# A change to a kernel

A Trainium2 kernel in Tile. Each change is traced through the code before it is run; then its result is given, and at the end why.

## The inputs

From the reference program:

~~~python
D_MODEL = 1024
BATCH = 1
SEQ = 1024
DEPTH = 2
DEC_BATCH = 8
DEC_SEQ = 16
PAST_LEN = 256
CHUNK = 64
HEAD_DIM = 64
N_HEADS_A = 8
BAND_CHUNKS = 8
BAND_PAST = BAND_CHUNKS * CHUNK
MAX_REL = 128
N_HEADS_B = 4
WIDTH_A = N_HEADS_A * HEAD_DIM
WIDTH_B = N_HEADS_B * 2 * HEAD_DIM
ATTN_IN = 3 * WIDTH_A + 3 * WIDTH_B
ATTN_OUT = WIDTH_A + WIDTH_B
CONV_WIDTH = 3
D_FF = -(-8 * D_MODEL // (3 * 256)) * 256
ROPE_THETA = 10000.0
EPS = 1e-6
Q_BLOCK = 128
NEG = -1e30
N_ATTN_LAYERS = (DEPTH + 1) // 2
N_CONV_LAYERS = DEPTH // 2
kernel_name = "chunk_stream_hybrid_band_diff_conv"
_drawn_inputs = setup_inputs
def setup_inputs(seed: int = 0) -> dict:
    key = jax.random.key(seed)
    ks = jax.random.split(key, 32)
    f = jnp.float32
    a_past = min(BAND_PAST, PAST_LEN)
    nrm = lambda k, shape, scale: jax.random.normal(k, shape, f) * scale
    return {
        'x_prompt': nrm(ks[0], (BATCH, SEQ, D_MODEL), 1.0),
        'x_sample': nrm(ks[1], (DEC_BATCH, DEC_SEQ, D_MODEL), 1.0),
        'cache_a_k': nrm(ks[2], (N_ATTN_LAYERS, DEC_BATCH, a_past, N_HEADS_A, HEAD_DIM), 1.0),
        'cache_a_v': nrm(ks[3], (N_ATTN_LAYERS, DEC_BATCH, a_past, N_HEADS_A, HEAD_DIM), 1.0),
        'cache_b_k': nrm(ks[4], (N_ATTN_LAYERS, DEC_BATCH, PAST_LEN, N_HEADS_B, 2, HEAD_DIM), 1.0),
        'cache_b_v': nrm(ks[5], (N_ATTN_LAYERS, DEC_BATCH, PAST_LEN, N_HEADS_B, 2 * HEAD_DIM), 1.0),
        'state_conv': nrm(ks[6], (N_CONV_LAYERS, DEC_BATCH, CONV_WIDTH - 1, D_MODEL), 1.0),
        'norm_mix': 1.0 + nrm(ks[7], (DEPTH, D_MODEL), 0.02),
        'norm_ffn': 1.0 + nrm(ks[8], (DEPTH, D_MODEL), 0.02),
        'norm_final': 1.0 + nrm(ks[9], (D_MODEL,), 0.02),
        'w_attn_in': nrm(ks[10], (N_ATTN_LAYERS, D_MODEL, ATTN_IN), D_MODEL ** -0.5),
        'w_attn_out': nrm(ks[11], (N_ATTN_LAYERS, ATTN_OUT, D_MODEL), ATTN_OUT ** -0.5),
        'rel_bias': nrm(ks[12], (N_ATTN_LAYERS, N_HEADS_A, 2 * MAX_REL + 1), 0.1),
        'lambda_q1': nrm(ks[13], (N_ATTN_LAYERS, HEAD_DIM), 0.1),
        'lambda_k1': nrm(ks[14], (N_ATTN_LAYERS, HEAD_DIM), 0.1),
        'lambda_q2': nrm(ks[15], (N_ATTN_LAYERS, HEAD_DIM), 0.1),
        'lambda_k2': nrm(ks[16], (N_ATTN_LAYERS, HEAD_DIM), 0.1),
        'subln_g': 1.0 + nrm(ks[17], (N_ATTN_LAYERS, 2 * HEAD_DIM), 0.02),
        'w_conv_in': nrm(ks[18], (N_CONV_LAYERS, D_MODEL, 3 * D_MODEL), D_MODEL ** -0.5),
        'conv_w': nrm(ks[19], (N_CONV_LAYERS, CONV_WIDTH, D_MODEL), CONV_WIDTH ** -0.5),
        'w_conv_out': nrm(ks[20], (N_CONV_LAYERS, D_MODEL, D_MODEL), D_MODEL ** -0.5),
        'w_ffn_gate': nrm(ks[21], (DEPTH, D_MODEL, D_FF), D_MODEL ** -0.5),
        'w_ffn_up': nrm(ks[22], (DEPTH, D_MODEL, D_FF), D_MODEL ** -0.5),
        'w_ffn_down': nrm(ks[23], (DEPTH, D_FF, D_MODEL), D_FF ** -0.5),
    }
def setup_inputs(seed=0):
    import zlib
    import numpy as np
    out = dict(_drawn_inputs(seed))
    spreads = {}
    factors = {'norm_ffn': 2.728, 'norm_final': 2.846, 'rel_bias': 7.019, 'subln_g': 3.652}
    for name, (base, spread) in spreads.items():
        noise = np.random.default_rng([zlib.crc32(name.encode()), seed]).standard_normal(out[name].shape)
        drawn = base * np.exp(spread * noise) if base else spread * noise
        out[name] = __import__('jax').numpy.asarray(drawn.astype(out[name].dtype))
    for name, factor in factors.items():
        out[name] = (out[name] * factor).astype(out[name].dtype)
    return out
~~~

## The kernel

This version passes the check below. Parts that the changes do not touch are left out, as marked.

~~~python
import heapq
import math
from contextlib import ExitStack
import numpy as np
import concourse.bass as bass
import concourse.tile as tile
from concourse import mybir
from concourse.masks import make_identity
F32 = mybir.dt.float32
F32R = mybir.dt.float32r
I32 = mybir.dt.int32
AF = mybir.ActivationFunctionType
ALU = mybir.AluOpType
DRAM = bass.MemoryType.DRAM
PSUM = bass.MemoryType.PSUM
P = 128
D = 1024
SEQ = 1024
DB, DS = 8, 16
NS = DB * DS
T = SEQ + NS
NB = 3
BLK = T // NB
KT = D // P
FF = 2816
FT = FF // P
PAST = 256
HD = 64
NHA, NHB = 8, 4
EPS = 1e-6
NEG = -1e30
LAM_INIT = 0.8 - 0.6 * math.exp(-0.0)
NY = 8
CHUNK = 4
PACE = 4.25
LAG = 8
TURN = 6
RBUFS = {"st": 6, "k": 2, "q": 2, "v": 4, "pT": 2, "ot": 2, "kc": 1, "vc": 1, "se": 3, "os": 2, "ks": 1, "qbd": 2, "vn": 1,
         "smask": 1, "bmask": 1, "rb": 3}
GBUFS = ({"bias": 2, "sb": 1, "e": 9}, {"tab": 2, "e": 5})
class Loom:
    def __init__(self):
        self.now, self.n, self.heap = 0, 0, []
    def spawn(self, gen, wait=0):
        self.n += 1
        heapq.heappush(self.heap, (self.now + wait, self.n, gen))
    def step(self):
        self.now += 1
        while self.heap and self.heap[0][0] <= self.now:
            at, n, gen = heapq.heappop(self.heap)
            wait = next(gen, None)
            if wait is not None:
                heapq.heappush(self.heap, (at + wait, n, gen))
    def drain(self):
        while self.heap:
            self.step()
class Banks:
    def __init__(self, tc, name, bufs):
        self.tc, self.name, self.bufs = tc, name, bufs
    def __enter__(self):
        self.stack = ExitStack().__enter__()
        self.pools = {t: self.stack.enter_context(self.tc.tile_pool(name=f"{self.name}{t}", bufs=n, space=PSUM, reuse_waits="tile")) for t, n in self.bufs.items()}
        return self
    def __exit__(self, *a):
        return self.stack.__exit__(*a)
    def tile(self, shape, dt, tag, name):
        return self.pools[tag].tile(shape, dt, tag=tag, name=name)
class K:
    def __init__(self, ctx, tc, i, o):
        self.tc, self.nc, self.i, self.o = tc, tc.nc, i, o
        self.ctx = ctx
        pool = lambda name, bufs, **kw: ctx.enter_context(tc.tile_pool(name=name, bufs=bufs, **kw))
        self.cp = pool("const", 1)
        self.tp = pool("tmp", 2)
        self.dp = pool("scratch", 1, space=DRAM)
        self.n = 0
        self.late = []
    def slot(self, name, shape=(P, T), dt=F32):
        self.n += 1
        return self.yp.tile(list(shape), dt, tag="y", name=f"{name}_{self.n}", bufs=NY)
    def tmp(self, name, shape, dt=F32, bufs=2):
        self.n += 1
        return self.tp.tile(list(shape), dt, tag=name, name=f"{name}_{self.n}", bufs=bufs)
    def get(self, tag, name, shape, dt=F32):
        self.n += 1
        pool, bufs = (self.rp, RBUFS[tag]) if tag in RBUFS else (self.gp, self.gbufs[tag])
        return pool.tile(list(shape), dt, tag=tag, name=f"{name}_{self.n}", bufs=bufs)
    def stage(self, name, dt=F32):
        return self.get("rb" if name == "rb" else "st", name, (P, BLK), dt)
    def early(self, name, dt=F32):
        return self.get({"sq": "ot", "ssq": "se", "diag": "pT", "rb": "rb"}[name], name, (P, BLK), dt)
    def small(self, name, dt=F32):
        self.n += 1
        return self.bp.tile([P, BLK], dt, tag=name, name=f"{name}_{self.n}", bufs=4 if name == "rb" else 2)
    def psum(self, pp, tag, shape=(P, BLK)):
        self.n += 1
        return pp.tile(list(shape), F32, tag=tag, name=f"ps_{tag}_{self.n}")
    def consts(self):
        nc, i, cp = self.nc, self.i, self.cp
        self.ident = cp.tile([P, P], F32, name="ident")
        make_identity(nc, self.ident)
        self.ones = cp.tile([P, P], F32, name="ones")
        nc.vector.memset(self.ones, 1.0)
        self.onesr = cp.tile([P, P], F32R, name="onesr")
        nc.vector.tensor_copy(self.onesr, self.ones)
        self.g = cp.tile([P, 5, KT], F32, name="gains")
        nc.sync.dma_start(self.g, i["gains"])
    def weights(self, src):
        nc = self.nc
        self.n += 1
        n = self.n
        raw = self.wp.tile([P, 8, P], F32, tag="wr", name=f"wr_{n}", bufs=2)
        nc.sync.dma_start(raw, src)
        hi = self.wp.tile([P, 8, P], F32R, tag="wh", name=f"wh_{n}", bufs=self.wbufs)
        lo = self.wp.tile([P, 8, P], F32R, tag="wl", name=f"wl_{n}", bufs=self.wbufs)
        nc.scalar.copy(hi, raw)
        nc.vector.tensor_tensor(lo, raw, hi.bitcast(F32), ALU.subtract)
        return hi, lo
    def mm3(self, ps, pairs, step=None):
        nc = self.nc
        n = len(pairs)
        for j, (wh, wl, xh, xl) in enumerate(pairs):
            nc.tensor.matmul(ps, wh, xh, start=(j == 0), stop=False)
            nc.tensor.matmul(ps, wh, xl, start=False, stop=False)
            nc.tensor.matmul(ps, wl, xh, start=False, stop=(j == n - 1))
            if step is not None:
                step()
        for late in self.late:
            late[0] -= 1
        due = [late for late in self.late if late[0] <= 0]
        self.late = [late for late in self.late if late[0] > 0]
        for late in due:
            late[1]()
    def product(self, ps, w, h, c, step=None):
        self.mm3(ps, [(w[0][:, k, :], w[1][:, k, :], h[k][0][:, c], h[k][1][:, c]) for k in range(KT)], step)
    def begin_norm(self, gi, htile, pp, tag, tmp=None, early=False):
        return {"gi": gi, "h": [None] * KT, "rb": [None] * NB, "acc": [None] * NB, "new": htile, "pp": pp, "tag": tag, "tmp": tmp or self.small, "early": early}
    def norm_tile(self, st, m, b, xb):
        nc = self.nc
        c = slice(b * BLK, (b + 1) * BLK)
        if st["new"] is not None:
            if st["h"][m] is None:
                st["h"][m] = (st["new"]("hh"), st["new"]("hl"))
            hi, lo = st["h"][m]
            gs = self.g[:, st["gi"], m:m + 1]
            if st["early"] and m % 2:
                nc.gpsimd.tensor_scalar(hi[:, c], xb, gs, 1.0, ALU.mult, ALU.mult)
            else:
                nc.scalar.activation(hi[:, c], xb, AF.Copy, scale=gs)
            nc.vector.scalar_tensor_tensor(lo[:, c], xb, gs, hi[:, c].bitcast(F32), ALU.mult, ALU.subtract)
        if not st["early"]:
            self.norm_sum(st, m, b, xb)
    def norm_sum(self, st, m, b, xb):
        nc = self.nc
        tp = st["tmp"]
        sq = tp("sq")
        nc.scalar.activation(sq, xb, AF.Square)
        if st["acc"][b] is None:
            st["acc"][b] = sq
        else:
            acc = tp("ssq")
            eng = nc.vector if (st["early"] and m % 3) or (st["new"] is None and m % 2) else nc.gpsimd
            eng.tensor_tensor(acc, st["acc"][b], sq, ALU.add)
            st["acc"][b] = acc
        if m == KT - 1:
            if st["early"]:
                self.norm_end(st, b)()
            elif b < NB - 1:
                self.late.append([3, lambda: self.late.append([5, self.norm_end(st, b)])])
            elif st["new"] is not None:
                self.late.append([1, lambda: self.late.append([2, self.norm_end(st, b)])])
            else:
                while self.late:
                    self.late.pop(0)[1]()
                self.norm_end(st, b)()
    def norm_end(self, st, b):
        tp = st["tmp"]
        ps = self.sums(st["pp"], st["tag"], st["acc"][b])
        r = self.rstd(ps[:, :3], D, *[self.tmp(t, (P, 3)) for t in "vty"])
        dg = self.diagonals(r, tp)
        def rest():
            q = self.spread(st["pp"], st["tag"], dg)
            rb = st["rb"][b] = tp("rb")
            self.nc.scalar.copy(rb, q)
            if "then" in st:
                st["then"](b, q, rb)
        return rest
    def sums(self, pp, tag, sq):
        ps = self.psum(pp, tag)
        for j in range(3):
            self.nc.tensor.matmul(ps[:, j:j + 1], sq[:, j * P:(j + 1) * P], self.ones[:, 0:1], start=True, stop=True)
        return ps
    def rstd(self, sums, width, v, t, y):
        ve = self.nc.vector
        ve.tensor_scalar(v, sums, 1.0 / width, EPS, ALU.mult, ALU.add)
        ve.tensor_scalar(t.bitcast(I32), v.bitcast(I32), 1, None, ALU.logical_shift_right)
        ve.tensor_scalar(y.bitcast(I32), t.bitcast(I32), -1.0, float(0x5F3759DF), ALU.mult, ALU.add)
        for _ in range(3):
            ve.scalar_tensor_tensor(t, y, -0.5, y, ALU.mult, ALU.mult)
            ve.tensor_tensor(t, t, v, ALU.mult)
            ve.scalar_tensor_tensor(y, t, 1.5, y, ALU.add, ALU.mult)
        return y
    def diagonals(self, r, tp):
# ... lines 204 to 208 left out
        for p in range(2):
            dg = tp("diag", F32R)
            for j in range(3):
                c, by = slice(j * P, (j + 1) * P), parts[:, p, j:j + 1].bitcast(F32)
                if p == 0:
                    nc.scalar.activation(dg[:, c], self.ident, AF.Copy, scale=by)
                else:
                    nc.gpsimd.tensor_scalar(dg[:, c], self.ident, by, 1.0, ALU.mult, ALU.mult)
            out.append(dg)
        return out
    def spread(self, pp, tag, dg):
        ps = self.psum(pp, tag)
        for p in range(2):
            self.nc.tensor.matmul(ps, self.onesr, dg[p], start=(p == 0), stop=(p == 1))
        return ps
    def accumulate(self, pp, x, y, wsrc, last=None, step=None, banks="g"):
        nc = self.nc
        nk = len(y)
        per = 8 // nk
        cut = [slice(b * BLK, (b + 1) * BLK) for b in range(NB)]
        def one(w, m, b):
            mm = m % per
            ps = self.psum(pp, banks[(m * NB + b) % len(banks)], (P, 512))[:, :BLK]
            self.mm3(ps, [(w[0][:, mm * nk + k, :], w[1][:, mm * nk + k, :], y[k][0][:, cut[b]], y[k][1][:, cut[b]]) for k in range(nk)], step)
            nc.vector.tensor_tensor(x[m][:, cut[b]], ps, x[m][:, cut[b]], ALU.add)
        if last is None:
            for mg in range(KT // per):
                w = self.weights(wsrc[mg])
                for m in range(mg * per, (mg + 1) * per):
                    for b in range(NB):
                        one(w, m, b)
        else:
            w = [self.weights(wsrc[mg]) for mg in range(KT // per)]
            for b in range(NB):
                for m in range(KT):
                    one(w[m // per], m, b)
                    last(m, b)
    def split(self, src):
        nc = self.nc
        hi = self.slot("sh", dt=F32R)
        lo = self.slot("sl", dt=F32R)
        nc.scalar.copy(hi, src)
        nc.vector.tensor_tensor(lo, src, hi.bitcast(F32), ALU.subtract)
        return hi, lo
    def lam(self):
        nc, i, cp = self.nc, self.i, self.cp
        lt = self.get("st", "lamin", (P, 4, HD))
        src = i["lam"]
        nc.sync.dma_start(lt, bass.AP(src.tensor, src.offset, [[0, P], [HD, 4], [1, HD]]))
        sm = cp.tile([P, 2], F32, name="lamsm")
        for j in range(2):
# ... lines 260 to 262 left out
        lam = cp.tile([P, 1], F32, name="lam")
# ... lines 264 to 266 left out
        pm = cp.tile([P, 2], F32, name="pm")
        nc.sync.dma_start(pm, i["parity"])
        lc = cp.tile([P, 1], F32, name="lamc")
        nc.vector.tensor_scalar(lc, pm[:, 1:2], lam, pm[:, 0:1], ALU.mult, ALU.add)
        self.lamc = lc
        sg = cp.tile([P, 1], F32, name="sublg")
        nc.sync.dma_start(sg, i["subln"])
        gs = cp.tile([P, 1], F32, name="subls")
        nc.vector.tensor_scalar(gs, sg, 1.0 - LAM_INIT, None, ALU.mult)
        self.gsub = gs
    def tables(self, rb):
        nc, i = self.nc, self.i
        t = [self.get("tab", nm, (P, T)) for nm in ("cos", "sin")]
        self.rot = []
        for b in range(NB):
            c = slice(b * BLK, (b + 1) * BLK)
            for z, nm in zip(t, ("cos", "sin")):
                nc.sync.dma_start(z[:, c], i[nm][:, c])
            nc.vector.tensor_tensor(t[0][:, c], t[0][:, c], rb[b], ALU.mult)
            nc.gpsimd.tensor_tensor(t[1][:, c], t[1][:, c], rb[b], ALU.mult)
            self.rot.append((t[0][:, c], t[1][:, c]))
    def project(self, pp, st, g, ft, loom, order, w, banks=""):
        nc, i = self.nc, self.i
        h = st["h"]
        u = {}
        tag = "e" if banks else "st"
        for n, (kind, b) in enumerate(order):
            if kind not in w:
                w[kind] = self.weights(i["w_in"][12 * g + 4 * kind + ft])
            c = slice(b * BLK, (b + 1) * BLK)
            ps = self.psum(pp, (banks + "g" * len(order))[n], (P, 512))[:, :BLK]
            self.product(ps, w[kind], h, c, loom.step)
            rb = st["rb"][b]
            z = self.get(tag, "z", (P, BLK))
            np_ = BLK if b < 2 else SEQ - 2 * BLK
            if kind == 2:
                nc.vector.tensor_tensor(z, ps, rb, ALU.mult)
                self.out_v(g, ft, b, z)
                loom.spawn(self.token_v(pp, g, u, b, z), 5)
                continue
            if g == 0:
                nc.vector.tensor_tensor(z, ps, rb, ALU.mult)
            else:
                if self.rot is None:
                    self.tables(st["rb"])
                sw = self.get(tag, "sw", (P, BLK))
                for q in range(4):
                    y = (q ^ 1) * 32
                    nc.scalar.copy(sw[q * 32:(q + 1) * 32, :], ps[y:y + 32, :])
                nc.vector.tensor_tensor(z, ps, self.rot[b][0], ALU.mult)
                nc.gpsimd.tensor_tensor(sw, sw, self.rot[b][1], ALU.mult)
                nc.gpsimd.tensor_tensor(z, z, sw, ALU.add)
            hi = self.get("st", "zh", (P, BLK), F32R)
            lo = self.get("st", "zl", (P, BLK), F32R)
            by = 0.125 if kind == 0 else 1.0
            nc.gpsimd.tensor_scalar(hi, z, by, 1.0, ALU.mult, ALU.mult)
            nc.vector.scalar_tensor_tensor(lo, z, by, hi.bitcast(F32), ALU.mult, ALU.subtract)
            pc = slice(b * BLK, b * BLK + np_)
            nc.sync.dma_start(self.qkd[kind][0][g][ft][:, pc], hi[:, :np_].bitcast(F32))
            nc.sync.dma_start(self.qkd[kind][1][g][ft][:, pc], lo[:, :np_].bitcast(F32))
            if kind == 1:
                self.out_k(g, ft, b, z, np_)
            if b == 2:
                zs = z[:, np_:]
                if kind == 1:
                    u["ks"] = self.get("ks", "ks", (P, NS))
                    nc.gpsimd.tensor_scalar(u["ks"], zs, 1.0, 1.0, ALU.mult, ALU.mult)
                else:
                    qb = self.get("qbd", "qbd", (P, DB, 2, DS))
                    nc.gpsimd.memset(qb, 0.0)
                    for half in range(2):
                        d = slice(half * HD, half * HD + HD)
# ... lines 339 to 341 left out
    def token_v(self, pp, g, u, b, z):
        pt = self.psum(pp, "t", (P, 512))
        for j in range(3):
            self.nc.tensor.transpose(pt[:, j * P:(j + 1) * P], z[:, j * P:(j + 1) * P], self.ident)
        self.split_v(g, u, b, pt)
        return
        yield
    def out_k(self, g, ft, b, z, np_):
        nc, o = self.nc, self.o
        first = SEQ - 512 if g == 0 else 0
        dst = o["akp" if g == 0 else "bkp"][ft]
        self.out_cols(dst, z, b, np_, first)
        if b == 2:
            nc.sync.dma_start(o["aks" if g == 0 else "bks"][ft], z[:, np_:])
    def out_v(self, g, ft, b, z):
        nc, o = self.nc, self.o
        first = SEQ - 512 if g == 0 else 0
        np_ = BLK if b < 2 else SEQ - 2 * BLK
        self.out_cols(o["avp" if g == 0 else "bvp"][ft], z, b, np_, first)
        if b == 2:
            nc.sync.dma_start(o["avs" if g == 0 else "bvs"][ft], z[:, np_:])
    def out_cols(self, dst, z, b, np_, first):
        a = max(first, b * BLK)
        e = b * BLK + np_
        if e > a:
            self.nc.sync.dma_start(dst[:, a - first:e - first], z[:, a - b * BLK:np_])
    def split_v(self, g, u, b, pt):
# ... lines 369 to 372 left out
        k = slice(3 * b, 3 * b + nt)
        src = pt[:, :nt * P].rearrange("p (k f) -> p k f", f=P)
        if g == 0:
            for hh in range(2):
                v = u["v"][hh]
                s = src[:, :, hh * HD:(hh + 1) * HD]
                nc.scalar.copy(v[:, k, :HD], s)
                nc.vector.tensor_tensor(v[:, k, HD:], s, v[:, k, :HD].bitcast(F32), ALU.subtract)
        else:
            vh, vl = u["v"]
            nc.scalar.copy(vh[:, k, :], src)
            nc.vector.tensor_tensor(vl[:, k, :], src, vh[:, k, :].bitcast(F32), ALU.subtract)
        if b == 2:
            u["vn"] = self.get("vn", "vn", (P, P))
            nc.scalar.copy(u["vn"], pt[:, nt * P:(nt + 1) * P])
    def load_k(self, g, h):
        nc = self.nc
        ft, rows = h // 2, slice((h % 2) * HD, (h % 2) * HD + HD)
        ks = self.get("k", "k", (P, SEQ), F32R)
        for p in range(2):
            nc.sync.dma_start(ks[p * HD:(p + 1) * HD, :].bitcast(F32), self.qkd[1][p][g][ft, rows, :])
        return ks
    def load_q(self, q, g, h, c):
        nc = self.nc
        ft, rows = h // 2, slice((h % 2) * HD, (h % 2) * HD + HD)
        for p in range(2):
            for half in range(2):
                nc.sync.dma_start(q[half * HD:(half + 1) * HD, p, :].bitcast(F32), self.qkd[0][p][g][ft, rows, c])
# ... lines 401 to 468 left out
    def split_p(self, pt, parts, zero):
        nc = self.nc
        both = self.get("pT", "pT", (P, 2, 512), F32R)
        if zero is not None:
            nc.gpsimd.memset(both[:, :, zero].bitcast(F32), 0.0)
        for c in parts:
            nc.scalar.copy(both[:, 0, c], pt[:, c])
            nc.vector.tensor_tensor(both[:, 1, c], pt[:, c], both[:, 0, c].bitcast(F32), ALU.subtract)
        return both
    def values_a(self, pp, loom, vs, tiles, ft, hh, gr):
# ... lines 479 to 481 left out
        fills = ([0], [1], [2, 3]) if gr == 0 else ([4], [3], [5], [2], [1, 6], [0, 7])
        def out(fill, pos, both, last):
            for kt in fill:
                a, z = pos[kt]
# ... lines 486 to 547 left out
    def sample(self, pp, loom, g, ft, u):
# ... lines 549 to 556 left out
        for half in range(2):
# ... lines 558 to 574 left out
            if g == 1:
                nc.vector.tensor_tensor(rc, rc, self.lamc, ALU.mult)
            nc.gpsimd.tensor_scalar(e, e, rc, 1.0, ALU.mult, ALU.mult)
            yield LAG
            pt = self.psum(pp, "t", (P, 512))[:, :3 * P].rearrange("p (k q) -> p k q", q=P)
# ... lines 580 to 582 left out
            nc.scalar.copy(eT, pt)
            wd = 32
            if g == 1:
                ev = eT.rearrange("p k (b m t) -> p k b m t", b=4, m=2)
                aT = self.get("se", "saT", (P, 3, 4, DS))
                for kt in range(3):
                    nc.vector.tensor_tensor(aT[:, kt], ev[:, kt, :, 0, :], ev[:, kt, :, 1, :], ALU.subtract)
                wd = DS
                eT = aT.rearrange("p k b t -> p k (b t)")
            yield TURN
            po = self.psum(pp, "t", (P, 512))
            kn = 0 if half == 0 else 2
            nc.tensor.matmul(po[:, :4 * wd], u["vn"], eT[:, kn, :], start=True, stop=False, skip_group_check=True)
            for b in range(4):
                c = slice(b * wd, (b + 1) * wd)
                for kt in range(2):
                    nc.tensor.matmul(po[:, c], v[:, b, kt, :], eT[:, old // P + kt, c], start=False, stop=(kt == 1), skip_group_check=True)
# ... lines 600 to 609 left out
    def subln(self, pp, h):
        nc = self.nc
        for b in range(NB):
            c = slice(b * BLK, (b + 1) * BLK)
            o = self.get("st", "ob", (P, BLK))
            nc.sync.dma_start(o, self.od[1][h][:, c])
            sq = self.get("st", "osq", (P, BLK))
            nc.scalar.activation(sq, o, AF.Square)
            yield 11
            ps = self.sums(pp, "t", sq)
            r = self.rstd(ps[:, :3], 2 * HD, *[self.tmp(t, (P, 3)) for t in "vty"])
            dg = self.diagonals(r, self.stage)
# ... lines 622 to 625 left out
    def attention(self, c):
        nc, i, tc = self.nc, self.i, self.tc
        dp = self.dp
        qk = lambda nm, w: dp.tile([4, P, w], F32, name=nm)
        self.qkd = [[[qk(f"s{kind}{p}{g}", SEQ) for g in range(2)] for p in range(2)] for kind in range(2)]
        self.od = [qk(f"o{g}", T) for g in range(2)]
        self.on = qk("on", T)
# ... lines 633 to 635 left out
        pool = lambda st_, name, **kw: st_.enter_context(tc.tile_pool(name=name, bufs=1, reuse_waits="tile", **kw))
        self.wp = pool(right, "w1", side="right")
        self.wbufs = 2
        self.rp = pool(right, "attn", side="right")
        pp = right.enter_context(Banks(tc, "ps1", {"g": 2, "s": 3, "t": 2, "v": 1}))
        group = ExitStack()
        hst = ExitStack()
        hp = pool(hst, "h1")
        def new(name):
            self.n += 1
            return hp.tile([P, T], F32R, tag="h", name=f"{name}_{self.n}", bufs=2 * KT)
        st = self.begin_norm(0, new, pp, "t", self.early, early=True)
        self.gp, self.gbufs = pool(group, "attn1", side="right"), GBUFS[1]
        w0 = {}
        for b in range(NB):
            if b < 2:
                w0[1 - b] = self.weights(i["w_in"][12 + 4 * (1 - b)])
            xs = []
            for m in range(KT):
                xb = self.get(("e", "q", "k", "v")[m % 4], "x0", (P, BLK))
                nc.sync.dma_start(xb, i["xT"][m][:, b * BLK:(b + 1) * BLK])
                self.norm_tile(st, m, b, xb)
                xs.append(xb)
            for m in range(KT):
                self.norm_sum(st, m, b, xs[m])
        self.smask = self.get("smask", "smask", (P, 512))
        nc.sync.dma_start(self.smask, i["smask"])
        self.bmask = self.get("bmask", "bmask", (P, 576))
        nc.gpsimd.memset(self.bmask, 0.0)
        nc.gpsimd.memset(self.bmask[0:HD, 512:576], NEG)
        self.lam()
        def switch():
            group.close()
            self.gp, self.gbufs = pool(group, "attn0", side="right"), GBUFS[0]
            return
            yield
        plain = [(kind, b) for kind in (1, 0, 2) for b in range(NB)]
        for g in (1, 0):
            for ft in range(4):
                order = plain
                if g == 1 and ft == 0:
                    order = [(kind, b) for b in range(NB) for kind in (1, 0)] + plain[6:]
                u = self.project(pp, st, g, ft, loom, order, w0, "ggsssv" if w0 else "")
# ... lines 679 to 691 left out
        for m in range(KT):
            x.append(xp.tile([P, T], F32, tag=f"x{m}", name=f"x_{m}"))
        self.yp = pool(c, "y")
        def heads(src, which):
            out = []
            for h in which:
                hi, lo = self.slot("oh", dt=F32R), self.slot("ol", dt=F32R)
                for b in range(NB):
                    cc = slice(b * BLK, (b + 1) * BLK)
                    t = self.get("st", "o", (P, BLK))
                    nc.sync.dma_start(t, src[h][:, cc])
                    nc.scalar.copy(hi[:, cc], t)
                    nc.vector.tensor_tensor(lo[:, cc], t, hi[:, cc].bitcast(F32), ALU.subtract)
                out.append((hi, lo))
            return out
        y0 = heads(self.on, (0, 1))
        for m in range(KT):
            nc.sync.dma_start(x[m], i["xT"][m])
        y1 = heads(self.on, (2, 3))
        self.accumulate(pp, x, y0, i["w_ao"][2], step=loom.step)
        y0 = heads(self.od[0], (0, 1))
        self.accumulate(pp, x, y1, i["w_ao"][3], step=loom.step)
        loom.drain()
        y1 = heads(self.od[0], (2, 3))
        self.accumulate(pp, x, y0, i["w_ao"][0], banks="gs")
        group.close()
        right.close()
        return x, y1
    def ffn(self, pp, li, x, st, last):
        nc, i = self.nc, self.i
        h = st["h"]
        groups = [list(range(a, min(a + CHUNK, FT))) for a in range(0, FT, CHUNK)]
        for c, fts in enumerate(groups):
            ys = []
            for f in fts:
                wg = self.weights(i["w_gu"][li, f, 0])
                wu = self.weights(i["w_gu"][li, f, 1])
                yh = self.slot("yh", dt=F32R)
                yl = self.slot("yl", dt=F32R)
                for b in range(NB):
                    cs = slice(b * BLK, (b + 1) * BLK)
                    pg = self.psum(pp, "g")
                    self.product(pg, wg, h, cs)
                    pu = self.psum(pp, "g")
                    self.product(pu, wu, h, cs)
                    rb = st["rb"][b]
                    tg = self.small("tg")
                    nc.vector.tensor_tensor(tg, pg, rb, ALU.mult)
                    nc.scalar.activation(tg, tg, AF.Silu)
                    tu = self.small("tu")
                    nc.vector.tensor_tensor(tu, pu, rb, ALU.mult)
                    nc.vector.tensor_tensor(tu, tg, tu, ALU.mult)
                    nc.scalar.copy(yh[:, cs], tu)
                    nc.vector.tensor_tensor(yl[:, cs], tu, yh[:, cs].bitcast(F32), ALU.subtract)
                ys.append((yh, yl))
            self.accumulate(pp, x, ys, i["w_down"][li][c], last if c == len(groups) - 1 else None)
    def conv(self, pp, x, st, last):
        nc, i, o = self.nc, self.i, self.o
        W = SEQ + 2
        SW = DS + 2
        h, rb = st["h"], st["rb"]
        tok = lambda z: z.rearrange("p (b t) -> p b t", t=DS)
        cuts = [slice(b * BLK, (b + 1) * BLK) for b in range(NB)]
        fts = 0
        for nk, wsrc in ((2, i["w_cout"][z]) for z in range(4)):
            ys = []
            for f in range(fts, fts + nk):
                def product(kind, b):
                    ps = self.psum(pp, "g")
                    self.product(ps, w[kind], h, cuts[b])
                    return ps
                cc = self.slot("cc")
                w = {}
                w[1] = self.weights(i["w_cin"][8 + f])
                for b in range(NB):
                    nc.vector.tensor_tensor(cc[:, cuts[b]], product(1, b), rb[b], ALU.mult)
                w[2] = self.weights(i["w_cin"][16 + f])
                xi = self.slot("xi", (P, W + DB * SW))
                xp = xi[:, :W]
                xs = xi[:, W:].rearrange("p (b t) -> p b t", t=SW)
                nc.gpsimd.memset(xp[:, 0:2], 0.0)
                nc.sync.dma_start(xs[:, :, 0:2], i["cstate"][f])
                for b in range(NB):
                    nc.vector.tensor_tensor(cc[:, cuts[b]], product(2, b), cc[:, cuts[b]], ALU.mult)
                    a = b * BLK
                    n = BLK if b < 2 else SEQ - a
                    nc.gpsimd.tensor_tensor(xp[:, 2 + a:2 + a + n], cc[:, a:a + n], rb[b][:, :n], ALU.mult)
                    if b == 2:
                        nc.gpsimd.tensor_tensor(xs[:, :, 2:], tok(cc[:, SEQ:]), tok(rb[b][:, n:]), ALU.mult)
                nc.sync.dma_start(o["cp"][f], xp[:, SEQ:SEQ + 2])
                nc.sync.dma_start(o["cs"][f], xs[:, :, DS:DS + 2])
                cv = cc
                cvs = tok(cv[:, SEQ:])
                tap = [self.cw[:, j, f:f + 1] for j in range(3)]
                nc.gpsimd.tensor_scalar(cv[:, :SEQ], xp[:, 2:], tap[2], 1.0, ALU.mult, ALU.mult)
                nc.gpsimd.tensor_scalar(cvs, xs[:, :, 2:], tap[2], 1.0, ALU.mult, ALU.mult)
                for j in (1, 0):
                    nc.vector.scalar_tensor_tensor(cv[:, :SEQ], xp[:, j:j + SEQ], tap[j], cv[:, :SEQ], ALU.mult, ALU.add)
                    nc.vector.scalar_tensor_tensor(cvs, xs[:, :, j:j + DS], tap[j], cvs, ALU.mult, ALU.add)
                for b in range(NB):
                    nc.gpsimd.tensor_tensor(cv[:, cuts[b]], cv[:, cuts[b]], rb[b], ALU.mult)
                w[0] = self.weights(i["w_cin"][f])
                for b in range(NB):
                    nc.vector.tensor_tensor(cv[:, cuts[b]], product(0, b), cv[:, cuts[b]], ALU.mult)
                ys.append(self.split(cv))
            fts += nk
            self.accumulate(pp, x, ys, wsrc, last if fts == KT else None)
    def run(self):
        nc, i, o, tc = self.nc, self.i, self.o, self.tc
        self.consts()
        c = self.ctx.enter_context(ExitStack())
        x, y = self.attention(c)
        with ExitStack() as c:
            pool = lambda name, **kw: c.enter_context(tc.tile_pool(name=name, bufs=1, side="right", reuse_waits="tile", **kw))
            self.wp = pool("w2")
            self.wbufs = 3
            self.bp = pool("blk")
            hp = pool("h2")
            pp = c.enter_context(Banks(tc, "ps2", {"g": 6, "n": 2}))
            col = lambda t, b: t[:, b * BLK:(b + 1) * BLK]
            def new(name):
                self.n += 1
                return hp.tile([P, T], F32R, tag="h", name=f"{name}_{self.n}", bufs=2 * KT)
            self.cw = self.tmp("convw", (P, 3, KT), bufs=1)
            nc.sync.dma_start(self.cw, i["convw"])
            st1 = self.begin_norm(1, new, pp, "n")
            self.accumulate(pp, x, y, i["w_ao"][1], lambda m, b: self.norm_tile(st1, m, b, col(x[m], b)))
            st2 = self.begin_norm(2, new, pp, "n")
            self.ffn(pp, 0, x, st1, lambda m, b: self.norm_tile(st2, m, b, col(x[m], b)))
            st3 = self.begin_norm(3, new, pp, "n")
            self.conv(pp, x, st2, lambda m, b: self.norm_tile(st3, m, b, col(x[m], b)))
            st4 = self.begin_norm(4, None, pp, "n")
            def final(b, q, rb):
                for m in (6, 7, 0, 1, 2, 3, 4, 5):
                    xb = col(x[m], b)
                    g = self.g[:, 4, m:m + 1]
                    if m > 5:
                        nc.gpsimd.tensor_scalar(xb, xb, g, 1.0, ALU.mult, ALU.mult)
                        nc.gpsimd.tensor_tensor(xb, xb, rb, ALU.mult)
                    else:
                        nc.vector.scalar_tensor_tensor(xb, xb, g, q, ALU.mult, ALU.mult)
                    nc.sync.dma_start(col(o["yT"][m], b), xb)
            st4["then"] = final
            last = lambda m, b: self.norm_tile(st4, m, b, col(x[m], b))
            self.ffn(pp, 1, x, st3, last)
def layouts(inp):
    a = {k: np.asarray(v) for k, v in inp.items()}
    c = np.ascontiguousarray
    cat = np.concatenate
    d = {}
    x = cat([a["x_prompt"].reshape(SEQ, D), a["x_sample"].reshape(NS, D)], 0)
    d["xT"] = c(x.T).reshape(KT, P, T)
    col = lambda v: v.reshape(KT, P).T
    d["gains"] = c(np.stack([col(a["norm_mix"][0]), col(a["norm_ffn"][0]), col(a["norm_mix"][1]), col(a["norm_ffn"][1]), col(a["norm_final"])], 1))
    d["convw"] = c(np.stack([col(a["conv_w"][0, j]) for j in range(3)], 1))
    w = a["w_attn_in"][0]
    d["w_in"] = c(w.reshape(KT, P, 24, P).transpose(2, 1, 0, 3))
    def acc(wm, nk):
        k = wm.shape[0] // P
        per = 8 // nk
        z = wm.reshape(k // nk, nk, P, KT // per, per, P)
        return c(z.transpose(0, 3, 2, 4, 1, 5)).reshape(k // nk, KT // per, P, 8, P)
    d["w_ao"] = acc(a["w_attn_out"][0], 2)
    d["w_cout"] = acc(a["w_conv_out"][0], 2)
    d["w_cin"] = c(a["w_conv_in"][0].reshape(KT, P, 24, P).transpose(2, 1, 0, 3))
    gu = np.stack([a["w_ffn_gate"], a["w_ffn_up"]], 1)
    d["w_gu"] = c(gu.reshape(2, 2, KT, P, FT, P).transpose(0, 4, 1, 3, 2, 5))
    d["w_down4"] = np.stack([acc(a["w_ffn_down"][l][:2560], 4) for l in range(2)])
    d["w_down2"] = np.stack([acc(a["w_ffn_down"][l][2560:], 2) for l in range(2)])
    tab = a["rel_bias"][0]
    def rel(off, nq, nk):
        return tab[:, np.clip(off + np.arange(nq)[:, None] - np.arange(nk)[None, :], -128, 128) + 128]
    d["bias_p"] = c(rel(512, P, 640))
    old, new = rel(PAST, DS, PAST), rel(0, DS, DS)
    rows = lambda z: z.reshape(4, 1, 2, DS, -1).repeat(4, 1).reshape(4, P, -1)
    old, new = rows(old), rows(np.tile(new, (1, 1, DB)))
    d["bias_s"] = c(cat([new[:, :, :P], old, new[:, :, :P]], 2))
    off = np.where(np.arange(P)[:, None] // 32 == np.arange(P)[None, :] // DS, 0.0, NEG).astype(np.float32)
    m = np.full((P, P), NEG, np.float32)
    sm = [m.copy(), m.copy()]
    sm[0][:, :64] = off[:, :64]
    sm[1][:, 64:] = off[:, :64]
    d["smask"] = c(cat([sm[0], np.zeros((P, PAST), np.float32), sm[1]], 1))
    d["lam"] = c(np.stack([a["lambda_q1"][0], a["lambda_k1"][0], a["lambda_q2"][0], a["lambda_k2"][0]]))
    d["subln"] = c(a["subln_g"][0].reshape(P, 1))
    par = (np.arange(P) // DS) % 2
    d["parity"] = c(np.stack([1 - par, par], 1).astype(np.float32))
    pos = cat([np.arange(SEQ), np.tile(PAST + np.arange(DS), DB)]).astype(np.float32)
    inv = (np.float32(10000.0) ** (-np.arange(32, dtype=np.float32) / np.float32(32))).astype(np.float32)
    ang = (pos[None, :] * inv[:, None]).astype(np.float32)
    d["cos"] = c(np.tile(np.cos(ang), (4, 1)).astype(np.float32))
    s = np.sin(ang).astype(np.float32)
    d["sin"] = c(cat([-s, s, -s, s], 0))
    ck = [a["cache_a_k"][0].reshape(2, 4, PAST, 4, P), a["cache_b_k"][0].reshape(2, 4, PAST, 4, P)]
    d["ck"] = c(np.stack([z.transpose(3, 0, 4, 1, 2) for z in ck]))
    cv = [a["cache_a_v"][0].reshape(2, 4, 2, P, 4, P), a["cache_b_v"][0].reshape(2, 4, 2, P, 4, P)]
    d["cv"] = c(np.stack([z.transpose(4, 0, 3, 1, 2, 5) for z in cv]))
    d["cstate"] = c(a["state_conv"][0].transpose(2, 0, 1).reshape(KT, P, DB, 2))
    return d
OUTS = {
    "yT": (KT, P, T), "akp": (4, P, 512), "aks": (4, P, NS), "avp": (4, P, 512), "avs": (4, P, NS),
    "bkp": (4, P, SEQ), "bks": (4, P, NS), "bvp": (4, P, SEQ), "bvs": (4, P, NS),
    "cp": (KT, P, 2), "cs": (KT, P, DB, 2),
}
def results(r):
    c = np.ascontiguousarray
    y = r["yT"].reshape(D, T).T
    kT = lambda z, n: c(z.reshape(512, n).T)
    return (
        c(y[:SEQ]).reshape(1, SEQ, D), c(y[SEQ:]).reshape(DB, DS, D),
# ... lines 902 to 905 left out
        kT(r["bks"], NS).reshape(1, DB, DS, NHB, 2, HD), kT(r["bvs"], NS).reshape(1, DB, DS, NHB, 2 * HD),
        c(r["cs"].reshape(D, DB, 2).transpose(1, 2, 0)).reshape(1, DB, 2, D),
    )
def kernel(**inputs):
    import concourse.bacc as _bacc
    import concourse.tile as _tile
    from concourse.bass_utils import run_bass_kernel_spmd as _run
    d = layouts(inputs)
    nc = _bacc.Bacc("TRN2", target_bir_lowering=False, num_devices=1)
    arrays, i, o = {}, {}, {}
    for name, a in d.items():
        arrays[f"in_{name}"] = a
        i[name] = nc.dram_tensor(f"in_{name}", a.shape, mybir.dt.from_np(a.dtype), kind="ExternalInput").ap()
    for name, shape in OUTS.items():
        o[name] = nc.dram_tensor(f"out_{name}", shape, F32, kind="ExternalOutput").ap()
    i["w_down"] = [[i["w_down4"][l, cc] for cc in range(5)] + [i["w_down2"][l, 0]] for l in range(2)]
    with _tile.TileContext(nc) as tc:
        with ExitStack() as ctx:
            K(ctx, tc, i, o).run()
    r = _run(nc, [arrays], core_ids=[0])
    return results({name: r.results[0][f"out_{name}"] for name in OUTS})
~~~

## The check

Each version is built for the chip and then run in the instruction-level simulator with its race detector on. The run must end, and the outputs must be finite and agree with the reference within bounds. A version can fail by a data race, a semaphore race, a deadlock, NaN or inf, wrong values, a read of memory that it has not written, or a refusal by the build. The simulator fills memory that was never written with NaN and refuses most reads of bytes that still belong to an earlier tile. Tile gives a tile its slot at its first write; tiles of one tag take their slots in the order in which the code first writes them, while other ready work may be reordered; a deadlock over slots is found when the kernel is built. The race detector takes semaphore waits and drains, with what follows from them, as order. Queue order serves between TensorE's matmuls and transposes, except in the row-tile case below; on another engine it does not order a compute instruction's write after an earlier compute instruction's read, whatever the distance. It also counts as data races, when nothing orders them, two engines on one PSUM bank and 32-partition quadrant, reads included; two matmuls from different row tiles of one tiling mode into one bank and quadrant; and two Pool instructions in which different Q7 cores both read or both write the same 16 partitions, the cores being counted from each operand's start partition. A wait on an engine's compute instruction covers its earlier compute instructions. Most reads of SBUF or PSUM bytes last written under another tensor's name are refused, padding included.

## Change 1, to the kernel above

~~~diff
--- before.py
+++ after.py
@@ -31,7 +31,7 @@
 NEG = -1e30
 LAM_INIT = 0.8 - 0.6 * math.exp(-0.0)
 NY = 8
-CHUNK = 4
+CHUNKS = (4, 4, 4, 4, 2, 4)
 PACE = 4.25
 LAG = 8
 TURN = 6
@@ -91,7 +91,7 @@
         return self.get({"sq": "ot", "ssq": "se", "diag": "pT", "rb": "rb"}[name], name, (P, BLK), dt)
     def small(self, name, dt=F32):
         self.n += 1
-        return self.bp.tile([P, BLK], dt, tag=name, name=f"{name}_{self.n}", bufs=4 if name == "rb" else 2)
+        return self.bp.tile([P, BLK], dt, tag=name, name=f"{name}_{self.n}", bufs={"rb": 4, "sq": 4, "ssq": 4}.get(name, 2))
     def psum(self, pp, tag, shape=(P, BLK)):
         self.n += 1
         return pp.tile(list(shape), F32, tag=tag, name=f"ps_{tag}_{self.n}")
@@ -105,14 +105,17 @@
         nc.vector.tensor_copy(self.onesr, self.ones)
         self.g = cp.tile([P, 5, KT], F32, name="gains")
         nc.sync.dma_start(self.g, i["gains"])
-    def weights(self, src):
+    def weights(self, src, spare=None):
         nc = self.nc
         self.n += 1
         n = self.n
         raw = self.wp.tile([P, 8, P], F32, tag="wr", name=f"wr_{n}", bufs=2)
         nc.sync.dma_start(raw, src)
-        hi = self.wp.tile([P, 8, P], F32R, tag="wh", name=f"wh_{n}", bufs=self.wbufs)
-        lo = self.wp.tile([P, 8, P], F32R, tag="wl", name=f"wl_{n}", bufs=self.wbufs)
+        if spare is None:
+            hi = self.wp.tile([P, 8, P], F32R, tag="wh", name=f"wh_{n}", bufs=self.wbufs)
+            lo = self.wp.tile([P, 8, P], F32R, tag="wl", name=f"wl_{n}", bufs=self.wbufs)
+        else:
+            hi, lo = spare("wh", (P, 8, P)), spare("wl", (P, 8, P))
         nc.scalar.copy(hi, raw)
         nc.vector.tensor_tensor(lo, raw, hi.bitcast(F32), ALU.subtract)
         return hi, lo
@@ -159,20 +162,21 @@
             st["acc"][b] = sq
         else:
             acc = tp("ssq")
-            eng = nc.vector if (st["early"] and m % 3) or (st["new"] is None and m % 2) else nc.gpsimd
+            eng = nc.vector if (st["early"] and m % 3) or (st["new"] is None and (m % 2 or m > 5)) else nc.gpsimd
             eng.tensor_tensor(acc, st["acc"][b], sq, ALU.add)
             st["acc"][b] = acc
         if m == KT - 1:
             if st["early"]:
                 self.norm_end(st, b)()
+            elif st["new"] is not None:
+                self.late.append([2, lambda: self.late.append([1, self.norm_end(st, b)])])
             elif b < NB - 1:
-                self.late.append([3, lambda: self.late.append([5, self.norm_end(st, b)])])
-            elif st["new"] is not None:
-                self.late.append([1, lambda: self.late.append([2, self.norm_end(st, b)])])
+                self.late.append([2, lambda: self.late.append([3, self.norm_end(st, b)])])
             else:
+                rest = self.norm_end(st, b)
                 while self.late:
                     self.late.pop(0)[1]()
-                self.norm_end(st, b)()
+                rest()
     def norm_end(self, st, b):
         tp = st["tmp"]
         ps = self.sums(st["pp"], st["tag"], st["acc"][b])
@@ -221,7 +225,7 @@
         for p in range(2):
             self.nc.tensor.matmul(ps, self.onesr, dg[p], start=(p == 0), stop=(p == 1))
         return ps
-    def accumulate(self, pp, x, y, wsrc, last=None, step=None, banks="g"):
+    def accumulate(self, pp, x, y, wsrc, last=None, step=None, banks="g", spare=None):
         nc = self.nc
         nk = len(y)
         per = 8 // nk
@@ -231,14 +235,16 @@
             ps = self.psum(pp, banks[(m * NB + b) % len(banks)], (P, 512))[:, :BLK]
             self.mm3(ps, [(w[0][:, mm * nk + k, :], w[1][:, mm * nk + k, :], y[k][0][:, cut[b]], y[k][1][:, cut[b]]) for k in range(nk)], step)
             nc.vector.tensor_tensor(x[m][:, cut[b]], ps, x[m][:, cut[b]], ALU.add)
-        if last is None:
+        if spare is None:
             for mg in range(KT // per):
                 w = self.weights(wsrc[mg])
                 for m in range(mg * per, (mg + 1) * per):
                     for b in range(NB):
                         one(w, m, b)
+                        if last is not None:
+                            last(m, b)
         else:
-            w = [self.weights(wsrc[mg]) for mg in range(KT // per)]
+            w = [self.weights(wsrc[mg], spare) for mg in range(KT // per)]
             for b in range(NB):
                 for m in range(KT):
                     one(w[m // per], m, b)
@@ -717,11 +723,14 @@
         group.close()
         right.close()
         return x, y1
-    def ffn(self, pp, li, x, st, last):
+    def ffn(self, pp, li, x, st, last, spare=None):
         nc, i = self.nc, self.i
         h = st["h"]
-        groups = [list(range(a, min(a + CHUNK, FT))) for a in range(0, FT, CHUNK)]
-        for c, fts in enumerate(groups):
+        f0 = 0
+        for c, nk in enumerate(CHUNKS):
+            fts = range(f0, f0 + nk)
+            f0 += nk
+            end = f0 == FT
             ys = []
             for f in fts:
                 wg = self.weights(i["w_gu"][li, f, 0])
@@ -744,7 +753,7 @@
                     nc.scalar.copy(yh[:, cs], tu)
                     nc.vector.tensor_tensor(yl[:, cs], tu, yh[:, cs].bitcast(F32), ALU.subtract)
                 ys.append((yh, yl))
-            self.accumulate(pp, x, ys, i["w_down"][li][c], last if c == len(groups) - 1 else None)
+            self.accumulate(pp, x, ys, i["w_down"][li][c], last if end else None, spare=spare if end else None)
     def conv(self, pp, x, st, last):
         nc, i, o = self.nc, self.i, self.o
         W = SEQ + 2
@@ -809,9 +818,9 @@
             hp = pool("h2")
             pp = c.enter_context(Banks(tc, "ps2", {"g": 6, "n": 2}))
             col = lambda t, b: t[:, b * BLK:(b + 1) * BLK]
-            def new(name):
+            def new(name, shape=(P, T)):
                 self.n += 1
-                return hp.tile([P, T], F32R, tag="h", name=f"{name}_{self.n}", bufs=2 * KT)
+                return hp.tile(list(shape), F32R, tag="h", name=f"{name}_{self.n}", bufs=2 * KT)
             self.cw = self.tmp("convw", (P, 3, KT), bufs=1)
             nc.sync.dma_start(self.cw, i["convw"])
             st1 = self.begin_norm(1, new, pp, "n")
@@ -833,7 +842,7 @@
                     nc.sync.dma_start(col(o["yT"][m], b), xb)
             st4["then"] = final
             last = lambda m, b: self.norm_tile(st4, m, b, col(x[m], b))
-            self.ffn(pp, 1, x, st3, last)
+            self.ffn(pp, 1, x, st3, last, new)
 def layouts(inp):
     a = {k: np.asarray(v) for k, v in inp.items()}
     c = np.ascontiguousarray
@@ -856,8 +865,9 @@
     d["w_cin"] = c(a["w_conv_in"][0].reshape(KT, P, 24, P).transpose(2, 1, 0, 3))
     gu = np.stack([a["w_ffn_gate"], a["w_ffn_up"]], 1)
     d["w_gu"] = c(gu.reshape(2, 2, KT, P, FT, P).transpose(0, 4, 1, 3, 2, 5))
-    d["w_down4"] = np.stack([acc(a["w_ffn_down"][l][:2560], 4) for l in range(2)])
-    d["w_down2"] = np.stack([acc(a["w_ffn_down"][l][2560:], 2) for l in range(2)])
+    wd, cut = a["w_ffn_down"], [P * sum(CHUNKS[:z]) for z in range(len(CHUNKS) + 1)]
+    for c_, nk in enumerate(CHUNKS):
+        d[f"w_down{c_}"] = np.stack([acc(wd[l][cut[c_]:cut[c_ + 1]], nk)[0] for l in range(2)])
     tab = a["rel_bias"][0]
     def rel(off, nq, nk):
         return tab[:, np.clip(off + np.arange(nq)[:, None] - np.arange(nk)[None, :], -128, 128) + 128]
@@ -918,7 +928,7 @@
         i[name] = nc.dram_tensor(f"in_{name}", a.shape, mybir.dt.from_np(a.dtype), kind="ExternalInput").ap()
     for name, shape in OUTS.items():
         o[name] = nc.dram_tensor(f"out_{name}", shape, F32, kind="ExternalOutput").ap()
-    i["w_down"] = [[i["w_down4"][l, cc] for cc in range(5)] + [i["w_down2"][l, 0]] for l in range(2)]
+    i["w_down"] = [[i[f"w_down{z}"][l] for z in range(len(CHUNKS))] for l in range(2)]
     with _tile.TileContext(nc) as tc:
         with ExitStack() as ctx:
             K(ctx, tc, i, o).run()
~~~

### Trace

1. The diff in order.
- `CHUNK` becomes `CHUNKS`, sizes 4,4,4,4,2,4.
- `small`: tags `sq` and `ssq` go from 2 to 4 buffers.
- `weights`: `spare` can supply the hi/lo tiles.
- `norm_sum`: the add for m = 6 of the last norm moves to DVE; the `late` counts change, and the last norm's final `rest()` comes after the flush.
- `accumulate`: without `spare` the order is m outer, b inner, with `last` called there; with `spare` it is b outer.
- `ffn`: group loop over `CHUNKS`, `spare` passed on the last group.
- `new` takes a shape; the last `ffn` gets `new`.
- `layouts` and `kernel`: one `w_down{z}` per group.

2. Weight layout. 4+4+4+4+2+4 = 22 = FT, so `end` is true once. The cuts are 0, 512, 1024, 1536, 2048, 2304, 2816 rows. For nk = 4, `acc` gives (1, 4, P, 8, P), and `[0]` leaves (4, P, 8, P), KT//per = 4 groups. For nk = 2 it gives (2, P, 8, P) with 4 outputs per group. Stacked over layers, `i[f"w_down{z}"][l]` then `wsrc[mg]` is a (P, 8, P) block. The index `mm * nk + k` reaches 1·4+3 = 7 or 3·2+1 = 7. The source rows match `fts`, because both follow `CHUNKS`. All eight blocks are used.

3. y slots: four f values take 8 slots of NY = 8, as the former groups of four did; the group of two takes 4. Their last readers are the matmuls of the same group's `accumulate`, which do not need later y tiles. No cycle.

4. Does m-outer order starve `sq`? Three partial sums are open at once. m=0 writes sq1, sq2, sq3, kept as acc. m=1,b=0 writes sq4 and ssq1, freeing sq1 and sq4. m=1,b=1 writes sq5 into a freed slot. At most 4 are live. For `ssq` at m=2,b=0: ssq1 to ssq3 are live and ssq4 takes the fourth; its add frees ssq1. At m=7: ssq16 to ssq18 are live, ssq19 takes the slot that ssq15 gave up. Four buffers are exactly enough; two would have locked.

5. Is `rb[b]` set in Python before use? After m=7,b=0 the entry is 2. `mm3` of (7,1) makes it 1, of (7,2) 0, so `norm_end(0)` runs and `[1, rest0]` is queued. The next phase's first `mm3` runs `norm_end(1)` then `rest0`, its second `norm_end(2)` and `rest1`, its third `rest2`. The tightest user is conv: `nc.vector.tensor_tensor(cc[...], product(1, b), rb[b], ALU.mult)`. Python evaluates `product(1, b)` before `rb[b]`, and the list is the same object, so b=0,1,2 find rb set at products 1,2,3. In `ffn`, `rb = st["rb"][b]` is read after two products per b. Set in time.

6. Overlap in `diag`, 2 buffers. In the first `mm3` the due order is `norm_end(1)`, then `rest0`, as the list holds late1 ahead of rest0. So b=1's two `diag` tiles are to be written while b=0's two await `spread`. Does this form a cycle? The new `diag` writes wait for spread0's matmuls. spread0 needs the old `diag` tiles, which are written, and an `n` bank. First writes in `n` run sums0, sums1, q0, sums2, q1, q2, with 2 banks. sums1 needs only ssq and a bank, and sums0's bank frees after `rstd` reads it, so q0 gets one without waiting for b=1's `diag`. The blocked write is on ACT or Pool, spread0 is on PE and is ready work that may go ahead. The second `mm3` repeats this: sums2 follows sums1's or q0's release, and q1 needs the other; q0's release is the rb copy, which itself waits for no new `diag`. `v`, `t`, `y` have two buffers and each is consumed by its own chain. `diagonals` has left-out lines for `parts`; the printed reads of `parts` are the `diag` writes, whose waits are as above. No cycle on printed lines.

7. rb, 4 buffers: three of the old norm are live, the new rb0 takes the fourth. The new rb1 needs the old rb0, whose readers all precede the final accumulate. Closed.

8. h slots for `spare`. st4 has `new` None, so it makes no h. The last `ffn` makes 4 groups × 2 = 8 tiles of 8·128·4 = 4096 bytes in 4608-byte slots, 16 in all. st3's h tiles are read last by the last group's `product` calls, earlier in the code; their release depends on nothing in the new weights. Each new tile is filled whole by `nc.scalar.copy(hi, raw)` and the DVE subtract before a matmul reads it, dtype F32R as before. `wr` has two buffers, each freed by those two instructions. All four pairs stay live through b=0..2, in 8 slots. `accumulate` elsewhere uses one pair per mg, out of 3 in the second phase.

9. Last norm, b outer. b=0: entry 2 runs out at (b=1, m=1), `rest` after three more, at m=4, where `final` scales x column block 0. The later matmuls' adds write blocks 1 and 2 only. b=1 finishes at (b=2, m=4), so `late` is empty at (7, b=2); `norm_end` then `rest()` follow. Nothing is left unflushed. The Vector add at m=6 has SBUF fp32 operands, both at partition 0, and Tile orders it behind the Vector and ACT writers.

10. PSUM: no new bank tag. `sums` uses start and stop per column without accumulation, so clearing bits in its bank harms nothing; spread tiles have their own bank. All are full 128-row matmuls, so no row-tile pair arises, and Tile serializes engines within a bank.

11. Space in the second phase, per partition. w2: 8 × 4096 = 32768. blk: 4+4+4+2+2+2 = 18 × 1536 = 27648. h2: 16 × 4608 = 73728. x: 8 × 4608 = 36864. y: largest is (1026+144)·4 = 4680, padded to 4704, × 8 = 37632. Sum 208640. Constants: 3 × 512 + 160 + six small ones at 32 = 1888. tmp: convw 96, v/t/y 6 × 32 = 192. Total 210816. The Trainium skill's SBUF size table leaves 224 − 16, about 208 KiB. About 2,000 bytes remain for any tmp and const tiles in left-out lines, whose sizes cannot be formed; the printed kind are a few words each. The attention phase does not use `small`, so it is unchanged. It fits on what is printed.

12. Weighing. No printed line shows a fault. The riskiest new access is the last group's weights written into h slots; it closes on st3's h having its last readers in `product` calls before `accumulate`. The next risks are the narrow `diag` overlap, closed by spread0 not depending on the newer tiles, and the roughly 2 KB of space left. The forecast is a pass.

Verdict before the run: it passes the check (chance of passing: 85 in 100).

### Result

The version passed the check.

## Why change 1 passed

A near version deadlocked:

~~~text
DeadlockException: Deadlock detected!
Tile sq_2021_8789 (needed by I-8790, InstActivation from kernel.py::160) is waiting for a slot of tag 'sq' of pool 'blk' (bufs=3); all of that tag's slots are held by sq_2013_8751, sq_2015_8763, sq_2017_8775.
Tile ps_g_2143_9398 (needed by I-9399, InstMatmult from kernel.py::126) is waiting for a slot of tag 'g' of pool 'ps2g' (bufs=6); all of that tag's slots are held by ps_g_2107_9135, ps_g_2117_9195, ps_g_2129_9263, ps_g_2132_9293, ps_g_2135_9326, ps_g_2136_9351.
[cut]
~~~

From that version to this one:

~~~diff
--- before.py
+++ after.py
@@ -92,5 +92,5 @@
     def small(self, name, dt=F32):
         self.n += 1
-        return self.bp.tile([P, BLK], dt, tag=name, name=f"{name}_{self.n}", bufs={"rb": 4, "sq": 3, "ssq": 4}.get(name, 2))
+        return self.bp.tile([P, BLK], dt, tag=name, name=f"{name}_{self.n}", bufs={"rb": 4, "sq": 4, "ssq": 4}.get(name, 2))
     def psum(self, pp, tag, shape=(P, BLK)):
         self.n += 1
~~~

The riskiest place is `accumulate` without `spare`. It now runs `for m` outside `for b in range(NB)` and calls `last(m, b)` inside, so three partial sums stay open at once.

At m = 0, `st["acc"][b] = sq` keeps three `sq` tiles. At m = 1, b = 0, `sq = tp("sq")` needs a fourth before `eng.tensor_tensor(acc, st["acc"][b], sq, ALU.add)` can free the first. The line `bufs={"rb": 4, "sq": 4, "ssq": 4}.get(name, 2)` gives exactly that fourth.

The near version differs only in `"sq": 3`. Its message fits: sq_2021 waits while sq_2013, sq_2015 and sq_2017 hold all three slots. The counter agrees, since m = 1 draws one PSUM name and two h names between 2017 and 2021. The add that would release sq_2013 itself reads sq_2021, so the wait closes on itself. The full `g` banks are likely downstream of it.

The same count holds for `ssq`: from m = 2 three sums are live and a fourth is being written, so four suffice. Three would lock by the same argument (not run).

The rule, a tile waits for a free slot of its tag, comes from the message and the code's `bufs`. The build finds this deadlock, so no program results.

The trace in hindsight. The forecast was right. Step 4 decided it: it counted three sums kept as `acc` plus sq4, "At most 4 are live", which is exactly the slot the near version lacks. The recounts agree: ssq19 at m = 7, b = 0; eight spare tiles in sixteen h slots; `final` for b = 0 at (b=1, m=4); 210816 bytes of about 208 KiB on the printed tiles. Step 6 rested partly on the left-out lines of `diagonals`, and step 11 on unseen small tiles. The pass settles both for the build and the simulator: the `diag` overlap did not deadlock, and the space was enough. It settles nothing about the chip.

To carry over. When a loop interchange keeps several running sums open at once, count for each rotating tag the open sums plus the tile being written, and compare that with `bufs`: three open sums need four slots here.
